# A change to a kernel

A Trainium2 kernel in raw Bass. Each change is traced through the code before it is run; then its result is given, and at the end why.

## The inputs

From the reference program:

~~~python
D_MODEL = 1024
BATCH = 1
SEQ = 256
DEPTH = 1
DEC_BATCH = 1
DEC_SEQ = 1024
PAST_LEN = 128
HEAD_DIM = 64
MIX_WIDTH = D_MODEL
ATTN_WIDTH = MIX_WIDTH // 2
GMLP_WIDTH = MIX_WIDTH - ATTN_WIDTH
N_ATTN_HEADS = ATTN_WIDTH // HEAD_DIM
N_GMLP_GROUPS = GMLP_WIDTH // HEAD_DIM
IN_PROJ_WIDTH = 3 * ATTN_WIDTH + 2 * GMLP_WIDTH
GMLP_CHUNK = 128
DILATED_BRANCHES = ((128, 1), (512, 4), (2048, 16))
ATTN_BLOCK = 64
N_REL_BUCKETS = 32
REL_MAX_DISTANCE = 1024
N_EXPERTS = 16
EC_CAPACITY_FACTOR = 2
D_FF_EXPERT = 2816
DEEPNORM_ALPHA = (2 * DEPTH) ** 0.25
DEEPNORM_BETA = (8 * DEPTH) ** -0.25
LN_EPS = 1e-5
kernel_name = 'hybrid_dilated_attn_gmlp_ec_moe_encoder'
_drawn_inputs = setup_inputs
def setup_inputs(seed: int = 0) -> dict:
    key = jax.random.key(seed)
    ks = jax.random.split(key, 20)
    f32 = jnp.float32
    nrm = lambda k, shape, s: jax.random.normal(k, shape, f32) * s
    return {
        'x_prompt': nrm(ks[0], (BATCH, SEQ, D_MODEL), 1.0),
        'x_sample': nrm(ks[1], (DEC_BATCH, DEC_SEQ, D_MODEL), 1.0),
        'rel_bias_table': nrm(ks[2], (N_REL_BUCKETS, N_ATTN_HEADS), 0.5),
        'w_in': nrm(ks[3], (DEPTH, D_MODEL, IN_PROJ_WIDTH), D_MODEL ** -0.5),
        'b_in': nrm(ks[4], (DEPTH, IN_PROJ_WIDTH), 0.02),
        'gmlp_ln_g': 1.0 + nrm(ks[5], (DEPTH, GMLP_WIDTH), 0.02),
        'gmlp_ln_b': nrm(ks[6], (DEPTH, GMLP_WIDTH), 0.02),
        'gmlp_w_s': nrm(ks[7], (DEPTH, N_GMLP_GROUPS, GMLP_CHUNK, GMLP_CHUNK), GMLP_CHUNK ** -0.5),
        'gmlp_b_s': 1.0 + nrm(ks[8], (DEPTH, N_GMLP_GROUPS, GMLP_CHUNK), 0.02),
        'w_out': nrm(ks[9], (DEPTH, MIX_WIDTH, D_MODEL), MIX_WIDTH ** -0.5 * DEEPNORM_BETA),
        'ln1_g': 1.0 + nrm(ks[10], (DEPTH, D_MODEL), 0.02),
        'ln1_b': nrm(ks[11], (DEPTH, D_MODEL), 0.02),
        'w_router': nrm(ks[12], (DEPTH, D_MODEL, N_EXPERTS), D_MODEL ** -0.5),
        'w_gate': nrm(ks[13], (DEPTH, N_EXPERTS, D_MODEL, D_FF_EXPERT), D_MODEL ** -0.5),
        'w_up': nrm(ks[14], (DEPTH, N_EXPERTS, D_MODEL, D_FF_EXPERT), D_MODEL ** -0.5),
        'w_down': nrm(ks[15], (DEPTH, N_EXPERTS, D_FF_EXPERT, D_MODEL), D_FF_EXPERT ** -0.5 * DEEPNORM_BETA),
        'ln2_g': 1.0 + nrm(ks[16], (DEPTH, D_MODEL), 0.02),
        'ln2_b': nrm(ks[17], (DEPTH, D_MODEL), 0.02),
    }
def setup_inputs(seed=0):
    import zlib
    import numpy as np
    out = dict(_drawn_inputs(seed))
    spreads = {}
    factors = {'b_in': 4.726,
     'gmlp_ln_g': 28.297,
     'gmlp_ln_b': 29.089,
     'gmlp_b_s': 32.613,
     'ln1_b': 2.676,
     'ln2_g': 8.137,
     'ln2_b': 8.21,
     'rel_bias_table': 5.874,
     'ln1_g': 2.688}
    for name, (base, spread) in spreads.items():
        noise = np.random.default_rng([zlib.crc32(name.encode()), seed]).standard_normal(out[name].shape)
        drawn = base * np.exp(spread * noise) if base else spread * noise
        out[name] = __import__('jax').numpy.asarray(drawn.astype(out[name].dtype))
    for name, factor in factors.items():
        out[name] = (out[name] * factor).astype(out[name].dtype)
    return out
~~~

## The kernel

This version passes the check below. Parts that the changes do not touch are left out, as marked.

~~~python
import math
from contextlib import ExitStack
import numpy as np
import concourse.bass as bass
from concourse import mybir
F32 = mybir.dt.float32
F32R = mybir.dt.float32r
U32 = mybir.dt.uint32
ALU = mybir.AluOpType
ACT = mybir.ActivationFunctionType
AX_X = mybir.AxisListType.X
P = 128
D = 1024
KT = D // P
L_PROMPT, L_SAMPLE = 256, 1024
TOKENS = L_PROMPT + L_SAMPLE
TILES = TOKENS // P
PT = L_PROMPT // P
HEADS, HD = 8, 64
AW = HEADS * HD
E_IN = 5 * AW
EXPERTS, FF = 16, 2816
FT = FF // P
CAP_P, CAP_S = 2 * L_PROMPT // EXPERTS, 2 * L_SAMPLE // EXPERTS
SLOTS = CAP_S + CAP_P
ALPHA = 2.0 ** 0.25
EPS = 1e-5
N_BUCKETS, MAX_DIST = 32, 1024
REL = 2 * L_SAMPLE
BIAS_W = L_SAMPLE - P + L_SAMPLE
MASKED = -1e30
CHUNK = 512
CHUNKS = [(c, min(CHUNK, FF - c)) for c in range(0, FF, CHUNK)]
NC = len(CHUNKS)
GU_UNITS = 44
UNITS = GU_UNITS + FT
RING = 20
SPLIT = 6
W_COLS = 256
UW = 1024
QUARTER = 256
FIN_RING = 4
def chunk_of(u):
    c = min(u // 8, NC - 1)
    nk = UW // CHUNKS[c][1]
    pair = (u - 8 * c) // 2
    return c, range(nk * pair, nk * pair + nk), u % 2
BATCH_ENDS = [11, 23, 35, 43, 55, 65]
NB = len(BATCH_ENDS)
FIRST_OF_BATCH = {end - (end - ([-1] + BATCH_ENDS)[i]) + 1: i for i, end in enumerate(BATCH_ENDS)}
CHUNK_END = [8 * c + 7 for c in range(NC - 1)] + [GU_UNITS - 1]
SHORT_BATCH = [min(i for i, b in enumerate(BATCH_ENDS) if b >= end) for end in CHUNK_END]
TURN_AT = [19, 27, 31, 39, 47, 51]
XS_TURN_AT = 55
LAST_SHORT_AT = 60
FIRST_UNITS = 5
FIN_AT = [16, 20, 25, 29, 34, 38, 43, 47, 52, 56]
# ... lines 58 to 70 left out
def build(nc, a, outs):
# ... lines 72 to 74 left out
    x1_d = nc.dram_tensor("x1_rows", (TOKENS, D), F32, kind="Internal").ap()
    acc_d = nc.dram_tensor("acc_rows", (TOKENS, D), F32, kind="Internal").ap()
    rel_d = nc.dram_tensor("rel_bias", (HEADS, REL), F32, kind="Internal").ap()
    def token_rows(prompt, sample, t):
        return prompt[0, t * P:(t + 1) * P, :] if t < PT else sample[0, (t - PT) * P:(t - PT + 1) * P, :]
    with ExitStack() as ctx:
        def sem(name):
            return ctx.enter_context(nc.semaphore(name))
        psum = ctx.enter_context(nc.psum_tensor("banks", [P, 8, 512], F32))
        HI, LO = 0, 1
        def place(name, start, *shape, dt=F32):
            with ExitStack() as alone:
                if start:
                    alone.enter_context(nc.sbuf_tensor(name + "_below", [P, start], F32))
                return alone.enter_context(nc.sbuf_tensor(name, [P, *shape], dt))[(slice(None),) * (1 + len(shape))]
# ... lines 90 to 104 left out
        kT = place("kT", 46848, 4, TOKENS)
# ... lines 106 to 108 left out
        gln_g, gln_b = gln[:, 0, :], gln[:, 1, :]
        def q_tile(et):
            return qT_first[:, et, :] if et < 3 else qT_last[:, 0, :]
        relT = place("relT", 0, 2, BIAS_W)
        scored = place("scored", 3840, 2, L_SAMPLE)
        probs = [place(f"probs{i}", at, L_SAMPLE) for i, at in enumerate((5888, 6912, 7936, 30976))]
        probsT = [place(f"probsT{i}", at, KT, P) for i, at in enumerate((8960, 9984, 29952, 18688))]
        q_parts = place("q_parts", 11008, 2, TOKENS, dt=F32R)
        k_high = place("k_high", 13568, 2, TOKENS, dt=F32R)
# ... lines 118 to 181 left out
        den = place("den", 52784, 8)
        rden = place("rden", 52800, 2)
# ... lines 184 to 187 left out
        s_wh, s_wl, s_xh = sem("win_high"), sem("win_low"), sem("x_high")
        s_oh, s_ol, s_ch = sem("wout_high"), sem("wout_low"), sem("catT_high")
        s_ident, s_table1 = sem("ident_ready"), sem("table_one")
        s_job = sem("job_done")
        s_free = {"act": sem("freed_by_act"), "dve": sem("freed_by_dve")}
        s_rel_out, s_relT = sem("rel_stored"), [sem(f"relT_in{i}") for i in range(2)]
        s_gelu = sem("gelu_done")
        s_stat, s_rstd, s_vn = sem("stats_done"), sem("rstd_ready"), sem("vn_ready")
        s_pool = sem("pool_chain")
        s_dch = sem("dve_chain")
        s_bq = sem("bq_scaled")
        s_qk, s_scored, s_probs = sem("qk_done"), sem("scored"), sem("probs_ready")
        s_soft = sem("probs_normalised")
        s_pt, s_ptc, s_pv, s_att = sem("probsT_done"), sem("probsT_copied"), sem("pv_done"), sem("att_out")
        s_wout, s_ln1, s_xa = sem("wout_in"), sem("ln1_in"), [sem(f"x_again{i}") for i in range(2)]
        s_sh, s_sl = sem("first_head_high"), sem("first_head_low")
        s_kq, s_rest = sem("qk_high"), sem("qk_rest")
        s_dup = [[sem(f"parts_in{i}{j}") for j in range(2)] for i in range(2)]
        s_catTc, s_mix = sem("catT_copied"), sem("mix_done")
        s_res = sem("resid_done")
        s_x1, s_ax1, s_x1st = sem("x1_ready"), sem("ax1_ready"), [sem(f"x1_stored{i}") for i in range(2)]
        s_x1T, s_x1Tc, s_log = sem("x1T_done"), sem("x1T_copied"), sem("logits_done")
        s_wr0, s_addup, s_lp, s_lpc = sem("router_zeros"), sem("sum_of_four_ready"), sem("logit_parts_done"), sem("logit_parts_copied")
        s_smx, s_sexp, s_aff, s_affT, s_affTc = (sem("logit_max"), sem("logit_exp"), sem("aff_ready"),
                                                 sem("affT_done"), sem("affT_copied"))
# ... lines 213 to 225 left out
        AHEAD = 2
# ... lines 227 to 234 left out
        CH = [(0, 512), (512, 512), (1024, 256)]
        BLOCKS = [("gv", 4 * AW), ("gu", 3 * AW), ("v", 2 * AW), ("k", AW), ("q", 0)]
        WUNITS = [(name, half, c + half * W_COLS) for name, c in BLOCKS for half in range(AW // W_COLS)]
# ... lines 238 to 251 left out
        unit_jobs = [1 + max(n for n, j in enumerate(jobs) if j[0] == name and
                             (j[1][0] // 2 == half if name in ("q", "k", "gu") else j[1][0] == half))
                     for name, half, _ in WUNITS]
        units = [(h, g, qt) for h in range(HEADS) for g in range(2)
                 for qt in range(PT if g == 0 else TILES - PT)]
        NU = len(units)
        glen = (L_PROMPT, L_SAMPLE)
        HU = NU // HEADS
        PIECES = [(0, L_PROMPT), (L_PROMPT, L_SAMPLE)]
        NP = NU // 2
        HIGH_STEPS = [(what, piece) for piece in range(2) for what in ("k", "q")]
        HIGH_AT = {0: (0, 1), 1: (2,), 2: (3,)}
        REST_STEPS = [(what, c) for what, c in (("q", 0), ("k", 0))] + \
                     [(what, c) for what in ("k", "q") for c in range(L_PROMPT, TOKENS, L_PROMPT)]
        REST_OF_PIECE = [{"q": 1, "k": 2}, {"k": 6, "q": 10}]
        PARTS_IN = 5 * 16
        def halves(h):
            return slice(HD * (h % 2), HD * (h % 2) + HD), slice(HD - HD * (h % 2), 2 * HD - HD * (h % 2))
        def again_tiles(h, piece):
            c0, cn = PIECES[piece]
            first = c0 // P + (c0 // P + 1 - h % 2) % 2
            return first // 2, slice(first, (c0 + cn) // P, 2)
        def by_tiles(t):
            return t.rearrange("p (t c) -> p t c", c=P)
        gtile = (0, PT)
        def tile_at(i):
            return (i + PT) % TILES
        def pair(e, c):
            first = (7 * e + c) % 3 * 2
            return first, first + 1
        def short_bank(e, c):
            return 6 + (7 * e + c) % 2
        def xs_banks(e):
            return *pair(e - 1, NC - 2), pair(e - 1, NC - 1)[1], short_bank(e - 1, NC - 1)
        block = ctx.enter_context(nc.Block())
        def unit_src(e, u):
            if u < GU_UNITS:
                c, ks, kind = chunk_of(u)
                c0, n = CHUNKS[c]
                return (w_gate, w_up)[kind][e, ks[0] * P:(ks[-1] + 1) * P, c0:c0 + n].rearrange("(k p) f -> p k f", p=P)
            return w_down[e, (u - GU_UNITS) * P:(u - GU_UNITS + 1) * P, :]
        def unit_dst(n):
            if n % UNITS < GU_UNITS:
                return raw[:, n % RING, :].rearrange("p (k f) -> p k f", k=len(chunk_of(n % UNITS)[1]))
            return raw[:, n % RING, :]
        @block.sync
        def _(sp):
            def load_win(n):
                if n >= 2:
                    sp.wait_ge(s_wl, n - 1)
                c = WUNITS[n][2]
                sp.dma_start(win_raw[:, n % 2], w_in[:, c:c + W_COLS].rearrange("(k p) f -> p k f", p=P)).then_inc(s_win[n % 2], 16)
# ... lines 304 to 323 left out
            sp.wait_ge(s_free["dve"], freed[rel_jobs[-1]])
            sp.dma_start(rel_d[:, :], rel_bias[0:HEADS, :]).then_inc(s_rel_out, 16)
            for n in range(3, len(WUNITS)):
                load_win(n)
            sp.wait_ge(s_job, len(jobs))
            sp.wait_ge(s_rel_out, 16)
            def load_relT(h):
                if h >= 2:
                    sp.wait_ge(s_scored, 10 * (h - 1))
                src = bass.AP(tensor=rel_d.tensor, offset=h * REL, ap=[[1, P], [1, BIAS_W]])
                sp.dma_start(relT[:, h % 2, :], src).then_inc(s_relT[h % 2], 16)
            load_relT(0)
            load_relT(1)
# ... lines 337 to 340 left out
            def load_x(t):
                if t >= 2:
                    sp.wait_ge(s_res, t - 1)
                sp.dma_start(x_again[:, t % 2], token_rows(a["x_prompt"], a["x_sample"], tile_at(t))).then_inc(s_xa[t % 2], 16)
            def copy_parts(h, piece):
                here, there = halves(h)
                slot, (c0, cn) = h % 2, PIECES[piece]
                cols, done = slice(c0, c0 + cn), s_dup[h % 2][piece]
                first, tiles = again_tiles(h, piece)
                n = cn // P // 2
                sp.wait_ge(s_kq, len(HIGH_STEPS) * (h - 1) + HIGH_STEPS.index(("k", piece)) + 1)
                sp.dma_start(k_high[there, slot, cols].bitcast(F32), k_high[here, slot, cols].bitcast(F32)).then_inc(done, 16)
                sp.wait_ge(s_kq, len(HIGH_STEPS) * (h - 1) + HIGH_STEPS.index(("q", piece)) + 1)
                sp.dma_start(by_tiles(q_again[slot][there, :].bitcast(F32))[:, first:first + n, :],
                             by_tiles(q_parts[here, slot, :].bitcast(F32))[:, tiles, :]).then_inc(done, 16)
                for what in REST_OF_PIECE[piece]:
                    sp.wait_ge(s_rest, len(REST_STEPS) * (h - 1) + REST_OF_PIECE[piece][what])
# ... lines 358 to 403 left out
            def job(name):
                n = jn[0]
                assert jobs[n][0] == name
                if n >= 8:
                    eng, c = jobs[n - 8][2], freed[n - 8]
                    if c > waited[eng]:
                        pe.wait_ge(s_free[eng], c)
                        waited[eng] = c
                jn[0] += 1
                return psum[:, n % 8, :], jobs[n][1]
            def three_parts(out, w_of, x_of, first, last_one):
                for n, (wp, xp) in enumerate(((HI, HI), (HI, LO), (LO, HI))):
                    last = nc.tensor.matmul(out, w_of(wp), x_of(xp), start=first and n == 0, stop=last_one and n == 2)
                return last
            def turn_x(t):
                pe.wait_ge(s_x[t], 16)
                for i in range(2):
                    bank, _ = job("xT")
                    for k in range(4):
                        last = nc.tensor.transpose(bank[:, k * P:(k + 1) * P], x_rows[:, t, (4 * i + k) * P:(4 * i + k + 1) * P], ident)
                    last.then_inc(s_job, 1)
            def rows_unit(name, w, t):
                bank, _ = job(name)
                for k in range(KT):
                    last = three_parts(bank[:, 0:W_COLS], lambda p: x_parts[:, p, k, t * P:(t + 1) * P],
                                       lambda p: w[:, p, k, :], k == 0, k == KT - 1)
                last.then_inc(s_job, 1)
# ... lines 431 to 501 left out
            def turn_probs(m):
                pe.wait_ge(s_soft, m + 1)
                if m >= 1:
                    pe.wait_ge(s_ptc, m)
                for kt in range(glen[units[m][1]] // P):
                    last = nc.tensor.transpose(psum[:, 4 + kt // 4, kt % 4 * P:(kt % 4 + 1) * P],
                                               probs[m % 4][:, kt * P:(kt + 1) * P], ident)
                last.then_inc(s_pt, 1)
            def values(r):
                h, g, _ = units[2 * r]
                nk = glen[g] // P
                pe.wait_ge(s_ptc, 2 * r + 2)
                if r >= 2:
                    pe.wait_ge(s_att, 2 * r - 2)
                for kt in range(nk):
                    for i in range(2):
                        last = nc.tensor.matmul(psum[HD * i:HD * i + HD, 6 + r % 2, 0:P],
                                                v_rows[:, gtile[g] + kt, h * HD:(h + 1) * HD], probsT[(2 * r + i) % 4][:, kt, :],
                                                start=kt == 0, stop=kt == nk - 1)
                last.then_inc(s_pv, 2)
# ... lines 522 to 549 left out
            def x1_transposes(t):
                pe.wait_ge(s_x1, t + 1)
                for k in range(KT):
                    last = nc.tensor.transpose(psum[:, 6 + k // 4, k % 4 * P:(k % 4 + 1) * P], x1[:, t % 2, k * P:(k + 1) * P], ident)
                last.then_inc(s_x1T, 1)
            def logit_parts(t):
                pe.wait_ge(s_x1Tc, t + 1)
                if t >= 1:
                    pe.wait_ge(s_affTc, t)
                for j in range(2):
                    for g in range(4):
                        last = nc.tensor.matmul(psum[32 * g:32 * g + 32, 1, 0:P], wr[:, 2 * g + j, :], x1T[:, t % 2, 2 * g + j, :],
                                                start=j == 0, stop=j == 1)
                last.then_inc(s_lp, 1)
            def logits(t):
                pe.wait_ge(s_lpc, t + 1)
                nc.tensor.matmul(psum[:, 1, 0:EXPERTS], lpart, addup, start=True, stop=True).then_inc(s_log, 1)
            def aff_transpose(t):
                pe.wait_ge(s_aff, t + 1)
                if t >= 1:
                    pe.wait_ge(s_affTc, t)
                nc.tensor.transpose(psum[:, 1, 0:P], aff[:, t % 2, :], ident).then_inc(s_affT, 1)
# ... lines 572 to 590 left out
            def xs_transposes(e):
                banks = xs_banks(e)
                pe.wait_ge(s_gath, 16 * (e + 1))
                for k in range(KT):
                    last = nc.tensor.transpose(psum[:, banks[k // 4], k % 4 * P:(k % 4 + 1) * P], xs[:, k * P:(k + 1) * P], ident)
                last.then_inc(s_xsT, 1)
                if e % 4 == 0:
                    pe.wait_ge(s_gath_p, 16 * (e // 4 + 1))
                    for k in range(KT):
                        last = nc.tensor.transpose(psum[:, banks[2 + k // 4], k % 4 * P:(k % 4 + 1) * P], xs_p[:, k * P:(k + 1) * P], ident)
                    last.then_inc(s_xsTp, 1)
# ... lines 602 to 641 left out
            def hidden_transposes(e, c):
                C, n = e * NC + c, CHUNKS[c][1]
                gate_bank, up_bank = pair(e, c)
                pe.wait_ge(s_mul, C + 1)
                pe.wait_ge(s_mul_p, C + 1)
                for i in range(n // P):
                    nc.tensor.transpose(psum[:, gate_bank, i * P:(i + 1) * P], hid[:, c % 2, i * P:(i + 1) * P], ident)
                nc.tensor.transpose(psum[0:n // 4, up_bank, 0:P], hid_p[:, c % 2, 0:n // 4], ident).then_inc(s_hT, 1)
# ... lines 650 to 662 left out
            def short_down(e, end):
                first = BATCH_ENDS[BATCH_ENDS.index(end) - 1] + 1 - GU_UNITS
                if first == 0:
                    pe.wait_ge(s_mul_p, e * NC + NC - 1)
                pe.wait_ge(s_hp, e * NC + (end - GU_UNITS) // 4 + 1)
                for f in range(first, end - GU_UNITS + 1):
                    for g in range(4):
                        last = nc.tensor.matmul(psum[32 * g:32 * g + 32, short_bank(e, NC), 0:QUARTER], h_short[:, f, :],
                                                raw[:, (e * UNITS + GU_UNITS + f) % RING, g * QUARTER:(g + 1) * QUARTER],
                                                start=f == 0, stop=f == FT - 1)
                last.then_inc(s_raw, 1)
# ... lines 674 to 695 left out
        def _(act):
            act.dma_start(rowb, a["b_in"][0:1, 4 * AW:5 * AW].to_broadcast([P, AW])).then_inc(s_rowb, 16)
            act.dma_start(table[0:N_BUCKETS, :], a["rel_bias_table"]).then_inc(s_rel_in, 16)
            def split_win(u):
                act.wait_ge(s_win[u % 2], 16 * (u // 2 + 1))
                if u >= 2:
                    act.wait_ge(s_job, unit_jobs[u - 2])
                nc.scalar.copy(win_parts[:, HI, u % 2], win_raw[:, u % 2]).then_inc(s_wh, 1)
            split_win(0)
            gel, unit = 0, 2
            for n, (name, arg, eng) in enumerate(jobs):
# ... lines 707 to 735 left out
                elif name == "ws":
                    nc.scalar.copy(wsT[:, arg], bank.rearrange("p (g q) -> p g q", q=P)).then_inc(s_free["act"], 1)
                else:
                    et, c = arg
# ... lines 740 to 746 left out
                    nc.scalar.activation(dst, bank[:, 0:cn], ACT.Identity, bias=b,
                                         scale=-(HD ** -0.5) if name == "q" else 1.0).then_inc(s_free["act"], 1)
            def first_high(piece):
                (c0, cn), (here, there) = PIECES[piece], halves(0)
                cols = slice(c0, c0 + cn)
                first, tiles = again_tiles(0, piece)
                n = cn // P // 2
                nc.scalar.copy(k_high[here, 0, cols], kT[here, 0, cols]).then_inc(s_sh, 1)
                nc.scalar.copy(q_parts[here, 0, cols], q_tile(0)[here, cols]).then_inc(s_sh, 1)
                nc.scalar.copy(k_high[there, 0, cols], kT[here, 0, cols]).then_inc(s_sh, 1)
                nc.scalar.copy(by_tiles(q_again[0][there, :])[:, first:first + n, :],
                               by_tiles(q_tile(0)[here, :])[:, tiles, :]).then_inc(s_sh, 1)
            def split_high(h, step):
                what, piece = HIGH_STEPS[step]
                c0, cn = PIECES[piece]
                here, cols = halves(h)[0], slice(c0, c0 + cn)
                if h >= 2 and step == 0:
                    act.wait_ge(s_qk, HU * (h - 1))
                src = (q_tile(h // 2) if what == "q" else kT[:, h // 2, :])[here, cols]
                nc.scalar.copy((q_parts if what == "q" else k_high)[here, h % 2, cols], src).then_inc(s_kq, 1)
            def probs_copy(m):
                act.wait_ge(s_pt, m + 1)
                if m >= 4:
                    act.wait_ge(s_pv, (m - 4) // 2 * 2 + 2)
                nk = glen[units[m][1]] // P
                src = psum[:, 4:6, :].rearrange("p b (k c) -> p (b k) c", c=P)[:, 0:nk, :]
                nc.scalar.copy(probsT[m % 4][:, 0:nk, :], src).then_inc(s_ptc, 1)
            def exponent(n):
                L = glen[units[n][1]]
                act.wait_ge(s_scored, n + 1)
                if n >= 4:
                    act.wait_ge(s_pt, n - 3)
                nc.scalar.activation(probs[n % 4][:, 0:L], scored[:, n % 2, 0:L], ACT.Exp, bias=nmx[:, n % 4:n % 4 + 1],
                                     scale=-1.0, accum_out=den[:, n % 8:n % 8 + 1]).then_inc(s_probs, 1)
            act.wait_ge(s_free["act"], sum(e == "act" for _, _, e in jobs))
            act.wait_ge(s_job, len(jobs))
            for piece in range(2):
                first_high(piece)
            for p in range(NP + 1):
                h, i = divmod(p, NP // HEADS)
                if p >= 1:
                    probs_copy(2 * p - 2)
                if p < NP:
                    exponent(2 * p)
                if h + 1 < HEADS:
                    for step in HIGH_AT.get(i, ()):
                        split_high(h + 1, step)
                if p >= 1:
                    probs_copy(2 * p - 1)
                if p < NP:
                    exponent(2 * p + 1)
            def cat_copy(t):
                if t >= 2:
                    act.wait_ge(s_mix, t - 1)
                tokens = slice(tile_at(t) * P, (tile_at(t) + 1) * P)
                nc.scalar.copy(catT[:, HI, t % 2, 0:4], attT[:, :, tokens])
                nc.scalar.copy(catT[:, HI, t % 2, 4:8], gmT[:, :, tokens]).then_inc(s_ch, 1)
            act.wait_ge(s_att, NU)
            act.wait_ge(s_wout, 16)
            cat_copy(0)
            for k in range(KT):
                nc.scalar.copy(wout_hi[:, k, :], wout[:, k, :]).then_inc(s_oh, 1)
            for t in range(TILES + 2):
                if t >= 2:
                    m = t - 2
                    act.wait_ge(s_lp, m + 1)
                    if m >= 1:
                        act.wait_ge(s_log, m)
                    nc.scalar.copy(lpart, psum[:, 1, 0:P]).then_inc(s_lpc, 1)
                    act.wait_ge(s_smx, m + 1)
                    if m >= 2:
# ... lines 818 to 822 left out
                if 1 <= t <= TILES:
# ... lines 824 to 829 left out
                    if m >= 2:
                        act.wait_ge(s_lp, m - 1)
                    nc.scalar.copy(x1T[:, m % 2], psum[:, 6:8, :].rearrange("p b (k c) -> p (b k) c", c=P)).then_inc(s_x1Tc, 1)
            def xs_copy(e):
                act.wait_ge(s_xsT, e + 1)
                banks = xs_banks(e)
                for b in range(2):
                    nc.scalar.copy(xs_parts[:, HI, 4 * b:4 * b + 4, :], psum[:, banks[b], :].rearrange("p (k c) -> p k c", k=4)).then_inc(s_xsH, 1)
                if e % 4 == 0:
                    act.wait_ge(s_xsTp, e // 4 + 1)
                    for b in range(2):
                        last = nc.scalar.copy(xs_short[:, 4 * b:4 * b + 4, :], psum[:, banks[2 + b], :].rearrange("p (k c) -> p k c", k=4))
                    last.then_inc(s_xsP, 1)
            def silu(e, c):
                n = CHUNKS[c][1]
                act.wait_ge(s_unit, e * UNITS + CHUNK_END[c] + 1)
                if e * NC + c >= 2:
                    act.wait_ge(s_mul, e * NC + c - 1)
                nc.scalar.activation(sg[:, c % 2, 0:n], psum[:, pair(e, c)[0], 0:n], ACT.Silu).then_inc(s_silu, 1)
            def silu_short(e, c):
                n4 = CHUNKS[c][1] // 4
                act.wait_ge(s_raw, e * NB + SHORT_BATCH[c] + 1)
                if e * NC + c >= 2:
                    act.wait_ge(s_mul_p, e * NC + c - 1)
                nc.scalar.activation(sg_p[:, c % 2, 0:n4], psum[:, short_bank(e, c), 0:n4], ACT.Silu).then_inc(s_silu_p, 1)
            def hidden_high(e, c):
                f0, nf = CHUNKS[c][0] // P, CHUNKS[c][1] // P
                gate_bank, up_bank = pair(e, c)
                act.wait_ge(s_hT, e * NC + c + 1)
                nc.scalar.copy(h_parts[:, HI, f0:f0 + nf, :], psum[:, gate_bank, 0:nf * P].rearrange("p (f s) -> p f s", s=P)).then_inc(s_hh, 1)
                if nf == 4:
                    nc.scalar.copy(h_short[:, f0:f0 + 4, :],
                                   psum[:, up_bank, 0:P].rearrange("p (f s) -> p f s", s=CAP_P)).then_inc(s_hp, 1)
                else:
                    quarters = psum[0:64, up_bank, 0:P].rearrange("p (f i s) -> p f i s", i=2, s=CAP_P)
                    nc.scalar.copy(h_short[0:64, f0:f0 + 2, :], quarters[:, :, 0, :])
                    nc.scalar.copy(h_short[64:P, f0:f0 + 2, :], quarters[:, :, 1, :]).then_inc(s_hp, 1)
            def ys_rows(e):
                act.wait_ge(s_unit, e * UNITS + UNITS)
                if e:
                    act.wait_ge(s_scat, e * 32)
                for half in range(2):
                    nc.scalar.activation(ys[:, 512 * half:512 * half + 512], psum[:, pair(e, NC)[half], :], ACT.Copy, scale=gates[:, 0, e:e + 1])
            def ys_short(e):
                act.wait_ge(s_raw, e * NB + NB)
                nc.scalar.activation(ys_p, psum[:, short_bank(e, NC), 0:QUARTER], ACT.Copy, scale=gates[:, 1, e:e + 1]).then_inc(s_ys, 1)
            def normalise(i):
                act.wait_ge(s_frs, i + 1)
                nc.scalar.activation(fin[i % FIN_RING], fin[i % FIN_RING], ACT.Identity,
                                     bias=nmr[:, i:i + 1], scale=rstd[:, i:i + 1]).then_inc(s_norm, 1)
            def store(i):
                act.wait_ge(s_fin, i + 1)
                act.dma_start(token_rows(out_prompt, out_sample, i), fin[i % FIN_RING]).then_inc(s_out[i % FIN_RING], 16)
            def unit_high(n):
                act.wait_ge(s_unit_in[n % RING], 16 * (n // RING + 1))
                if n >= SPLIT:
                    act.wait_ge(s_unit, n - SPLIT + 1)
                nc.scalar.copy(w_parts[:, HI, n % SPLIT, :], raw[:, n % RING, :]).then_inc(s_hi, 1)
# ... lines 888 to 914 left out
        def _(dve):
            chain = [0]
            def link(ins):
                chain[0] += 1
                ins.then_inc(s_dch, 1)
                dve.wait_ge(s_dch, chain[0])
            nc.vector.memset(table[N_BUCKETS:N_BUCKETS + 1, :], 1.0).then_inc(s_table1, 1)
            def gmlp_stats(t):
                dve.wait_ge(s_gelu, TILES + t + 1)
                if t:
                    dve.wait_ge(s_stat, t)
                link(nc.vector.bn_stats(stats[:, 0, :], vn[:, t, :]))
                nc.vector.bn_aggr(mv[:, t, :], stats[:, 0, :]).then_inc(s_stat, 1)
            def gmlp_norm(t):
                dve.wait_ge(s_rstd, t + 1)
                link(nc.vector.scalar_tensor_tensor(vn[:, t, :], vn[:, t, :], mv[:, t, 0:1], gln_g, ALU.subtract, ALU.mult))
                nc.vector.scalar_tensor_tensor(vn[:, t, :], vn[:, t, :], rstd[:, t:t + 1], gln_b, ALU.mult, ALU.add).then_inc(s_vn, 1)
            def low(out, whole, high):
                return nc.vector.tensor_tensor(out, whole, high.bitcast(F32), ALU.subtract)
            def split_win(u):
                dve.wait_ge(s_wh, u + 1)
                low(win_parts[:, LO, u % 2], win_raw[:, u % 2], win_parts[:, HI, u % 2]).then_inc(s_wl, 1)
            split_win(0)
            nat, unit = 0, 2
            for n, (name, arg, eng) in enumerate(jobs):
# ... lines 940 to 983 left out
                elif name == "v":
# ... lines 985 to 988 left out
                    done(nc.vector.tensor_tensor(v_rows[:, t, cols], bank[:, 0:W_COLS], v_bias[:, cols], ALU.add))
            def first_low(piece):
                (c0, cn), (here, there) = PIECES[piece], halves(0)
                cols = slice(c0, c0 + cn)
                dve.wait_ge(s_sh, 4 * piece + 1)
                low(k_low[here, 0, cols], kT[here, 0, cols], k_high[here, 0, cols]).then_inc(s_sl, 1)
                dve.wait_ge(s_sh, 4 * piece + 2)
                low(q_parts[there, 0, cols], q_tile(0)[here, cols], q_parts[here, 0, cols]).then_inc(s_sl, 1)
                low(k_low[there, 0, cols], kT[here, 0, cols], k_high[here, 0, cols]).then_inc(s_sl, 1)
            def add_bias(n):
                h, g, qt = units[n]
                L = glen[g]
                dve.wait_ge(s_qk, n // 2 * 2 + 2)
                if n >= 2:
                    dve.wait_ge(s_probs, n - 1)
                if g == 0 and qt == 0:
                    dve.wait_ge(s_relT[h % 2], 16 * (h // 2 + 1))
                hi = qt * P + L_SAMPLE - 1
                lo = hi - (L - 1)
                bias = relT[:, h % 2, lo:hi + 1][:, ::-1]
                src = psum[:, 2 * (n % 2):2 * (n % 2) + 2, :].rearrange("p b c -> p (b c)")[:, 0:L]
                nc.vector.tensor_tensor_reduce(out=scored[:, n % 2, 0:L], in0=src, in1=bias, scale=1.0, scalar=3e38,
                                               op0=ALU.add, op1=ALU.min, accum_out=nmx[:, n % 4:n % 4 + 1]).then_inc(s_scored, 1)
            def normalise_probs(m):
                pr = probs[m % 4][:, 0:glen[units[m][1]]]
                dve.wait_ge(s_probs, m + 1)
                if m >= 2:
                    dve.wait_ge(s_soft, m - 1)
                link(nc.vector.reciprocal(rden[:, m % 2:m % 2 + 1], den[:, m % 8:m % 8 + 1]))
                nc.vector.tensor_scalar(pr, pr, rden[:, m % 2:m % 2 + 1], None, ALU.mult).then_inc(s_soft, 1)
            def attended(m):
                h, g, qt = units[m]
                t0 = (gtile[g] + qt) * P
                dve.wait_ge(s_pv, m // 2 * 2 + 2)
                nc.vector.tensor_copy(attT[HD * (h % 2):HD * (h % 2) + HD, h // 2, t0:t0 + P],
                                      psum[HD * (m % 2):HD * (m % 2) + HD, 6 + m // 2 % 2, 0:P]).then_inc(s_att, 1)
            dve.wait_ge(s_job, len(jobs))
            for piece in range(2):
                first_low(piece)
            nc.vector.memset(wr, 0.0).then_inc(s_wr0, 1)
            for p in range(NP + 2):
                if p < NP:
                    add_bias(2 * p)
                if 1 <= p <= NP:
                    normalise_probs(2 * p - 1)
                if p < NP:
                    add_bias(2 * p + 1)
                    normalise_probs(2 * p)
                if p >= 2:
                    attended(2 * p - 4)
                    attended(2 * p - 3)
            def cat_low(t):
                dve.wait_ge(s_ch, t + 1)
                tokens = slice(tile_at(t) * P, (tile_at(t) + 1) * P)
                low(catT[:, LO, t % 2, 0:4], attT[:, :, tokens], catT[:, HI, t % 2, 0:4])
                low(catT[:, LO, t % 2, 4:8], gmT[:, :, tokens], catT[:, HI, t % 2, 4:8]).then_inc(s_catTc, 1)
            def layer_norm_1(t):
                dve.wait_ge(s_mix, t + 1)
                dve.wait_ge(s_xa[t % 2], 16 * (t // 2 + 1))
                r = resid[:, t % 2]
# ... lines 1049 to 1063 left out
                if t >= 2:
                    dve.wait_ge(s_x1st[t % 2], 32 * (t // 2))
                    dve.wait_ge(s_ax1, t - 1)
                    dve.wait_ge(s_x1T, t - 1)
                nc.vector.scalar_tensor_tensor(x1[:, t % 2], r, rstd[:, t:t + 1], ln1_b, ALU.mult, ALU.add).then_inc(s_x1, 1)
            def link_res(ins, t):
                ins.then_inc(s_res, 1)
                dve.wait_ge(s_res, t + 1)
            def soft_max(t):
                dve.wait_ge(s_log, t + 1)
                if t:
                    dve.wait_ge(s_smx, t)
                link(nc.vector.reduce_max(lmx, psum[:, 1, 0:EXPERTS], AX_X))
                nc.vector.tensor_scalar(smx[:, t % 2:t % 2 + 1], lmx, -1.0, None, ALU.mult).then_inc(s_smx, 1)
            def soft_norm(t):
                dve.wait_ge(s_sexp, t + 1)
                if t >= 2:
                    dve.wait_ge(s_affT, t - 1)
                dve.wait_ge(s_aff, t) if t else dve.wait_ge(s_att, NU)
                link(nc.vector.reciprocal(rden[:, 0:1], ssum[:, t % 2:t % 2 + 1]))
                nc.vector.tensor_scalar(aff[:, t % 2, 0:EXPERTS], aff_e[:, t % 2], rden[:, 0:1], None, ALU.mult).then_inc(s_aff, 1)
            def aff_copy(t):
                dve.wait_ge(s_affT, t + 1)
                half, col = divmod(t, 4)
                dst = aff_a[32 * half:32 * half + EXPERTS, col * P:(col + 1) * P]
                nc.vector.tensor_copy(dst, psum[0:EXPERTS, 1, 0:P]).then_inc(s_affTc, 1)
# ... lines 1090 to 1104 left out
            def top_round(i, rows):
                cur, nxt = lists[i % 2], lists[(i + 1) % 2]
                v8 = top_val[0:rows, 8 * i:8 * i + 8]
                link(nc.vector.max(v8, cur[0:rows, :]))
                nc.vector.max_index(top_idx[0:rows, 8 * i:8 * i + 8], v8, cur[0:rows, :])
                link(nc.vector.match_replace(nxt[0:rows, :], v8, cur[0:rows, :], -1.0))
            LONG = TILES - PT
# ... lines 1112 to 1162 left out
            def xs_low(e):
                for b in range(2):
                    ks = slice(4 * b, 4 * b + 4)
                    dve.wait_ge(s_xsH, 2 * e + b + 1)
                    low(xs_parts[:, LO, ks, :], psum[:, xs_banks(e)[b], :].rearrange("p (k c) -> p k c", k=4), xs_parts[:, HI, ks, :]).then_inc(s_xsL, 1)
            def hidden(e, c):
                n = CHUNKS[c][1]
                dve.wait_ge(s_silu, e * NC + c + 1)
                dve.wait_ge(s_unit, e * UNITS + CHUNK_END[c] + 1)
                if e * NC + c >= 2:
                    dve.wait_ge(s_hT, e * NC + c - 1)
                up = psum[:, pair(e, c)[0], n:2 * n] if c == NC - 1 else psum[:, pair(e, c)[1], 0:n]
                nc.vector.tensor_tensor(hid[:, c % 2, 0:n], sg[:, c % 2, 0:n], up, ALU.mult).then_inc(s_mul, 1)
            def hidden_short(e, c):
                n4 = CHUNKS[c][1] // 4
                dve.wait_ge(s_silu_p, e * NC + c + 1)
                if e * NC + c >= 2:
                    dve.wait_ge(s_hT, e * NC + c - 1)
                nc.vector.tensor_tensor(hid_p[:, c % 2, 0:n4], sg_p[:, c % 2, 0:n4], psum[:, short_bank(e, c), n4:2 * n4], ALU.mult).then_inc(s_mul_p, 1)
            def hidden_low(e, c):
                f0, nf = CHUNKS[c][0] // P, CHUNKS[c][1] // P
                dve.wait_ge(s_hh, e * NC + c + 1)
                low(h_parts[:, LO, f0:f0 + nf, :], psum[:, pair(e, c)[0], 0:nf * P].rearrange("p (f s) -> p f s", s=P),
                    h_parts[:, HI, f0:f0 + nf, :]).then_inc(s_hid, 1)
            def final_stats(i):
                t = fin[i % FIN_RING]
                dve.wait_ge(s_acc[i % FIN_RING], 16 * (i // FIN_RING + 1))
                if i:
                    dve.wait_ge(s_fst, i)
                for j in range(2):
                    ins = nc.vector.bn_stats(fin_stats[:, j, :], t[:, j * 512:(j + 1) * 512])
                link(ins)
                nc.vector.bn_aggr(mv[:, i, :], fin_stats).then_inc(s_fst, 1)
            def final_affine(i):
                if i == 0:
                    dve.wait_ge(s_ln2, 32)
                dve.wait_ge(s_norm, i + 1)
                t = fin[i % FIN_RING]
                link(nc.vector.tensor_tensor(t, t, ln2_g, ALU.mult))
                nc.vector.tensor_tensor(t, t, ln2_b, ALU.add).then_inc(s_fin, 1)
# ... lines 1203 to 1222 left out
            def last_stats(rows, count, mv_t):
                for j in range(2):
                    ins = nc.vector.bn_stats(fin_stats[0:count, j, :], rows[0:count, j * 512:(j + 1) * 512])
                link(ins)
                link(nc.vector.bn_aggr(mv_t, fin_stats[0:count]))
                dve.sem_inc(s_fst, 1)
            def last_norm(rows, count, g, ready):
                r = rows[0:count, :]
                link(nc.vector.scalar_tensor_tensor(r, r, mv[0:count, g, 0:1], ln2_g[0:count], ALU.subtract, ALU.mult))
                dve.wait_ge(s_frs, ready)
                nc.vector.scalar_tensor_tensor(r, r, rstd[0:count, g:g + 1], ln2_b[0:count], ALU.mult, ALU.add).then_inc(s_lfin, 1)
            dve.wait_ge(s_rows15, 32)
            dve.wait_ge(s_fst, TILES)
# ... lines 1236 to 1254 left out
        def _(pool):
            chain = [0]
            def link(ins):
                chain[0] += 1
                ins.then_inc(s_pool, 1)
                pool.wait_ge(s_pool, chain[0])
            nc.gpsimd.memset(ident, 0.0).then_inc(s_ident, 1)
            link(nc.gpsimd.memset(half_neg, -0.5))
            pool.wait_ge(s_ident, 1)
            nc.gpsimd.affine_select(out=ident, in_=ident, compare_op=ALU.not_equal, fill=1.0, base=0,
                                    pattern=[[-1, P]], channel_multiplier=1).then_inc(s_ident, 1)
            def rstds(lo, hi):
                for n in range(lo, hi):
                    t = n % TILES
                    pool.wait_ge(s_stat, n + 1)
                    if n:
                        pool.wait_ge(s_rstd, n)
                    link(nc.gpsimd.tensor_scalar(veps, mv[:, t, 1:2], EPS, None, ALU.add))
                    nc.gpsimd.tensor_tensor(rstd[:, t:t + 1], veps, half_neg, ALU.pow).then_inc(s_rstd, 1)
            rstds(0, TILES)
            def take_high_away(h, step):
                what, c0 = REST_STEPS[step]
                here, cols = halves(h)[0], slice(c0, c0 + L_PROMPT)
                pool.wait_ge(s_kq, len(HIGH_STEPS) * (h - 1) + HIGH_STEPS.index((what, int(c0 > 0))) + 1)
                whole = (q_tile(h // 2) if what == "q" else kT[:, h // 2, :])[here, cols]
                high = (q_parts if what == "q" else k_high)[here, h % 2, cols]
                nc.gpsimd.tensor_tensor(whole, whole, high.bitcast(F32), ALU.subtract).then_inc(s_rest, 1)
            for h in range(1, HEADS):
                for step in range(len(REST_STEPS)):
                    take_high_away(h, step)
            rstds(TILES, 2 * TILES)
            acc_q = acc_d.rearrange("t (q c) -> (t q) c", q=4)
            def rows_at(g, e, count):
                return bass.IndirectOffsetOnAxis(ap=idx[0:count, g, e:e + 1], axis=0)
            def gather(e):
                pool.indirect_dma_start(xs, None, x1_d, rows_at(0, e, P)).then_inc(s_gath, 16)
                if e % 4 == 0:
                    if e == 0:
                        pool.wait_ge(s_idx, 1)
                    pool.indirect_dma_start(xs_p, None, x1_d,
                                            bass.IndirectOffsetOnAxis(ap=idx_four[:, e // 4:e // 4 + 1], axis=0)).then_inc(s_gath_p, 16)
            for i in range(2):
                pool.wait_ge(s_x1st[i], 32 * (TILES // 2))
            pool.wait_ge(s_idx_long, 1)
            gather(0)
            pool.wait_ge(s_xsT, 1)
            gather(1)
            for e in range(EXPERTS - 1):
                pool.wait_ge(s_ys, e + 1)
                pool.indirect_dma_start(acc_d, rows_at(0, e, P), ys, None, compute_op=ALU.add).then_inc(s_scat, 16)
                pool.indirect_dma_start(acc_q, rows_at(2, e, P), ys_p, None, compute_op=ALU.add).then_inc(s_scat, 16)
                pool.wait_ge(s_scat, e * 32 + 32)
                pool.wait_ge(s_xsT, e + 2)
                if e < EXPERTS - 2:
                    gather(e + 2)
            pool.indirect_dma_start(xs, None, acc_d, rows_at(0, EXPERTS - 1, P)).then_inc(s_rows15, 16)
            pool.indirect_dma_start(rows_p, None, acc_q, rows_at(2, EXPERTS - 1, P)).then_inc(s_rows15, 16)
            def fetch(i):
                pool.dma_start(fin[i % FIN_RING], acc_d[i * P:(i + 1) * P, :]).then_inc(s_acc[i % FIN_RING], 16)
            def final_rstd(n, t, rows):
                pool.wait_ge(s_fst, n + 1)
                if n:
                    pool.wait_ge(s_frs, n)
                link(nc.gpsimd.tensor_scalar(veps[0:rows], mv[0:rows, t, 1:2], EPS, None, ALU.add))
                return nc.gpsimd.tensor_tensor(rstd[0:rows, t:t + 1], veps[0:rows], half_neg[0:rows], ALU.pow)
            for i in range(FIN_RING):
                fetch(i)
            for i in range(TILES):
                link(final_rstd(i, i, P))
                nc.gpsimd.tensor_scalar(nmr[:, i:i + 1], mv[:, i, 0:1], rstd[:, i:i + 1], -1.0, ALU.mult, ALU.mult).then_inc(s_frs, 1)
                if 2 <= i < TILES - FIN_RING + 2:
                    pool.wait_ge(s_out[(i - 2) % FIN_RING], 16 * ((i - 2) // FIN_RING + 1))
                    fetch(i - 2 + FIN_RING)
            final_rstd(TILES, 1, CAP_P).then_inc(s_frs, 1)
            for i in range(FIN_RING):
                pool.wait_ge(s_out[i], 16 * ((TILES - i + FIN_RING - 1) // FIN_RING))
            pool.wait_ge(s_lfin, 1)
            pool.indirect_dma_start(out_prompt[0], rows_at(1, EXPERTS - 1, CAP_P), xs_p[0:CAP_P, :], None).then_inc(s_res15, 16)
            final_rstd(TILES + 1, 0, CAP_S).then_inc(s_frs, 1)
            pool.wait_ge(s_lfin, 2)
            pool.indirect_dma_start(out_sample[0], bass.IndirectOffsetOnAxis(ap=out_idx[:, 0:1], axis=0), xs, None).then_inc(s_res15, 16)
            pool.wait_ge(s_res15, 32)
NAMES = ["x_prompt", "x_sample", "rel_bias_table", "w_in", "b_in", "gmlp_ln_g", "gmlp_ln_b", "gmlp_w_s", "gmlp_b_s",
         "w_out", "ln1_g", "ln1_b", "w_router", "w_gate", "w_up", "w_down", "ln2_g", "ln2_b"]
def kernel(**inputs):
# ... lines 1340 to 1344 left out
    for name in NAMES + list(constants):
        x = constants[name] if name in constants else np.ascontiguousarray(inputs[name])
        arrays["in_" + name] = x
        aps[name] = nc.dram_tensor("in_" + name, x.shape, mybir.dt.from_np(x.dtype), kind="ExternalInput").ap()
    outs = [nc.dram_tensor(n, (1, length, D), F32, kind="ExternalOutput").ap()
# ... lines 1350 to 1354 left out
~~~

## The check

Each version is built for the chip and then run in the instruction-level simulator with its race detector on. The run must end, and the outputs must be finite and agree with the reference within bounds. A version can fail by a data race, a semaphore race, a deadlock, NaN or inf, wrong values, a read of memory that it has not written, or a refusal by the build. The simulator fills memory that was never written with NaN and refuses most reads of bytes that still belong to an earlier tile.

## Change 1, to the kernel above

~~~diff
--- before.py
+++ after.py
@@ -197,7 +197,7 @@
         s_dch = sem("dve_chain")
         s_bq = sem("bq_scaled")
         s_qk, s_scored, s_probs = sem("qk_done"), sem("scored"), sem("probs_ready")
-        s_soft = sem("probs_normalised")
+        s_soft, s_rden = sem("probs_normalised"), sem("one_over_den")
         s_pt, s_ptc, s_pv, s_att = sem("probsT_done"), sem("probsT_copied"), sem("pv_done"), sem("att_out")
         s_wout, s_ln1, s_xa = sem("wout_in"), sem("ln1_in"), [sem(f"x_again{i}") for i in range(2)]
         s_sh, s_sl = sem("first_head_high"), sem("first_head_low")
@@ -261,6 +261,7 @@
         NP = NU // 2
         HIGH_STEPS = [(what, piece) for piece in range(2) for what in ("k", "q")]
         HIGH_AT = {0: (0, 1), 1: (2,), 2: (3,)}
+        REST_AT = {1: (0, 1), 2: (2, 3, 4), 3: (5, 6, 7), 4: (8, 9)}
         REST_STEPS = [(what, c) for what, c in (("q", 0), ("k", 0))] + \
                      [(what, c) for what in ("k", "q") for c in range(L_PROMPT, TOKENS, L_PROMPT)]
         REST_OF_PIECE = [{"q": 1, "k": 2}, {"k": 6, "q": 10}]
@@ -756,14 +757,6 @@
                 nc.scalar.copy(k_high[there, 0, cols], kT[here, 0, cols]).then_inc(s_sh, 1)
                 nc.scalar.copy(by_tiles(q_again[0][there, :])[:, first:first + n, :],
                                by_tiles(q_tile(0)[here, :])[:, tiles, :]).then_inc(s_sh, 1)
-            def split_high(h, step):
-                what, piece = HIGH_STEPS[step]
-                c0, cn = PIECES[piece]
-                here, cols = halves(h)[0], slice(c0, c0 + cn)
-                if h >= 2 and step == 0:
-                    act.wait_ge(s_qk, HU * (h - 1))
-                src = (q_tile(h // 2) if what == "q" else kT[:, h // 2, :])[here, cols]
-                nc.scalar.copy((q_parts if what == "q" else k_high)[here, h % 2, cols], src).then_inc(s_kq, 1)
             def probs_copy(m):
                 act.wait_ge(s_pt, m + 1)
                 if m >= 4:
@@ -783,14 +776,10 @@
             for piece in range(2):
                 first_high(piece)
             for p in range(NP + 1):
-                h, i = divmod(p, NP // HEADS)
                 if p >= 1:
                     probs_copy(2 * p - 2)
                 if p < NP:
                     exponent(2 * p)
-                if h + 1 < HEADS:
-                    for step in HIGH_AT.get(i, ()):
-                        split_high(h + 1, step)
                 if p >= 1:
                     probs_copy(2 * p - 1)
                 if p < NP:
@@ -1009,13 +998,19 @@
                 src = psum[:, 2 * (n % 2):2 * (n % 2) + 2, :].rearrange("p b c -> p (b c)")[:, 0:L]
                 nc.vector.tensor_tensor_reduce(out=scored[:, n % 2, 0:L], in0=src, in1=bias, scale=1.0, scalar=3e38,
                                                op0=ALU.add, op1=ALU.min, accum_out=nmx[:, n % 4:n % 4 + 1]).then_inc(s_scored, 1)
-            def normalise_probs(m):
-                pr = probs[m % 4][:, 0:glen[units[m][1]]]
+            def reciprocal_den(m):
                 dve.wait_ge(s_probs, m + 1)
                 if m >= 2:
                     dve.wait_ge(s_soft, m - 1)
-                link(nc.vector.reciprocal(rden[:, m % 2:m % 2 + 1], den[:, m % 8:m % 8 + 1]))
-                nc.vector.tensor_scalar(pr, pr, rden[:, m % 2:m % 2 + 1], None, ALU.mult).then_inc(s_soft, 1)
+                nc.vector.reciprocal(rden[:, m % 2:m % 2 + 1], den[:, m % 8:m % 8 + 1]).then_inc(s_rden, 1)
+            def split_high(h, step):
+                what, piece = HIGH_STEPS[step]
+                c0, cn = PIECES[piece]
+                here, cols = halves(h)[0], slice(c0, c0 + cn)
+                if h >= 2 and step == 0:
+                    dve.wait_ge(s_qk, HU * (h - 1))
+                src = (q_tile(h // 2) if what == "q" else kT[:, h // 2, :])[here, cols]
+                nc.vector.tensor_copy((q_parts if what == "q" else k_high)[here, h % 2, cols], src).then_inc(s_kq, 1)
             def attended(m):
                 h, g, qt = units[m]
                 t0 = (gtile[g] + qt) * P
@@ -1027,13 +1022,17 @@
                 first_low(piece)
             nc.vector.memset(wr, 0.0).then_inc(s_wr0, 1)
             for p in range(NP + 2):
+                h, i = divmod(p, NP // HEADS)
                 if p < NP:
                     add_bias(2 * p)
                 if 1 <= p <= NP:
-                    normalise_probs(2 * p - 1)
+                    reciprocal_den(2 * p - 1)
                 if p < NP:
                     add_bias(2 * p + 1)
-                    normalise_probs(2 * p)
+                    reciprocal_den(2 * p)
+                if h + 1 < HEADS:
+                    for step in HIGH_AT.get(i, ()):
+                        split_high(h + 1, step)
                 if p >= 2:
                     attended(2 * p - 4)
                     attended(2 * p - 3)
@@ -1272,16 +1271,32 @@
                     link(nc.gpsimd.tensor_scalar(veps, mv[:, t, 1:2], EPS, None, ALU.add))
                     nc.gpsimd.tensor_tensor(rstd[:, t:t + 1], veps, half_neg, ALU.pow).then_inc(s_rstd, 1)
             rstds(0, TILES)
-            def take_high_away(h, step):
+            def take_high_away(h, step, norms):
                 what, c0 = REST_STEPS[step]
                 here, cols = halves(h)[0], slice(c0, c0 + L_PROMPT)
                 pool.wait_ge(s_kq, len(HIGH_STEPS) * (h - 1) + HIGH_STEPS.index((what, int(c0 > 0))) + 1)
+                pool.wait_ge(s_soft, norms)
                 whole = (q_tile(h // 2) if what == "q" else kT[:, h // 2, :])[here, cols]
                 high = (q_parts if what == "q" else k_high)[here, h % 2, cols]
                 nc.gpsimd.tensor_tensor(whole, whole, high.bitcast(F32), ALU.subtract).then_inc(s_rest, 1)
-            for h in range(1, HEADS):
-                for step in range(len(REST_STEPS)):
-                    take_high_away(h, step)
+            def rest_before(m):
+                h, i = divmod((m + 1) // 2, NP // HEADS)
+                return min(h, HEADS - 1) * len(REST_STEPS) + (sum(len(REST_AT.get(j, ())) for j in range(i)) if h < HEADS - 1 else 0)
+            def normalise_probs(m):
+                pr = probs[m % 4][:, 0:glen[units[m][1]]]
+                pool.wait_ge(s_rden, m + 1)
+                if rest_before(m):
+                    pool.wait_ge(s_rest, rest_before(m))
+                nc.gpsimd.tensor_scalar(pr, pr, rden[:, m % 2:m % 2 + 1], None, ALU.mult).then_inc(s_soft, 1)
+            for p in range(NP + 1):
+                h, i = divmod(p, NP // HEADS)
+                if p >= 1:
+                    normalise_probs(2 * p - 1)
+                if p < NP:
+                    normalise_probs(2 * p)
+                if h + 1 < HEADS:
+                    for step in REST_AT.get(i, ()):
+                        take_high_away(h + 1, step, min(2 * p + 1, NU))
             rstds(TILES, 2 * TILES)
             acc_q = acc_d.rearrange("t (q c) -> (t q) c", q=4)
             def rows_at(g, e, count):
~~~

### Trace

1. The hunks in order.
- Adds semaphore `s_rden`.
- Adds `REST_AT`, ten steps spread over i = 1..4.
- Removes `split_high` from ScalarE, with its `s_qk` wait and `s_kq` increment.
- Removes its calls from the ScalarE loop.
- VectorE: `normalise_probs` becomes `reciprocal_den` (writes `rden`, increments `s_rden`, no `link`); `split_high` arrives as `tensor_copy` into `q_parts`/`k_high`, incrementing `s_kq`.
- VectorE loop calls both.
- GpSimd: `take_high_away` gains a wait on `s_soft`; the multiply on `probs` moves here, waits on `s_rden` and `s_rest`, increments `s_soft`; the two kinds are interleaved.

2. Numbers. NU = 8 × 10 = 80, HU = 10, NP = 40, NP // HEADS = 5, len(REST_STEPS) = 2 + 2×4 = 10, len(HIGH_STEPS) = 4. `REST_AT` holds 2+3+3+2 = 10 steps, indices 0..9 in order, so `s_rest` counts as before and ends at 70. `s_kq` ends at 28 with steps 0,1 at i=0, 2 at i=1, 3 at i=2.

3. Increment order of `s_rden` and `s_soft`. VectorE order: p=0 gives m=0; p=1 gives 1, 2; p=40 gives 79. GpSimd runs the same sequence. Each semaphore has one incrementing engine. Can two GpSimd increments of `s_soft` be in flight together? At p=1 norm(1) and norm(2) are adjacent, and norm(2) waits `s_rden` ≥ 3 and no `s_soft`. Reciprocal(2) waits `s_soft` ≥ 1 only. They touch `probs[1]` and `probs[2]`, `rden` columns 1 and 0. The Trainium skill, "GPSIMD Engine Reference", states that each core takes every instruction on its own 16 partitions in turn and that completion needs all eight cores; norm(1) therefore completes no later than norm(2), and value m+1 means norm(m) done.

4. `rden` and `den`. Is column m%2 overwritten while norm(m−2) reads it? `dve.wait_ge(s_soft, m - 1)` means norms 0..m−2 finished. Read after write: `pool.wait_ge(s_rden, m + 1)`. `den[:, m % 8]` is rewritten by exponent(m+8), which waits `s_pt` ≥ m+5; transpose m+4 waited `s_soft` ≥ m+5, which follows `s_rden` ≥ m+5. The later `soft_norm(0)` write of `rden[:, 0:1]` waits `s_att` ≥ 80, which follows values(39), `s_ptc` ≥ 80, `s_pt`, `s_soft` ≥ 80. All three orders are carried by semaphores.

5. `probs`. Exponent(m) writes it, reciprocal(m) waits `s_probs` ≥ m+1, norm(m) waits `s_rden`; TensorE waits `s_soft` ≥ m+1; exponent(m+4) waits `s_pt` ≥ m+1. All operands of the GpSimd multiply are F32 in SBUF, all 128 partitions, no PSUM. The same engine already issues a pointer scalar in `tensor_scalar(nmr..., rstd[:, i:i + 1], ...)`, and here `rden` is a placed SBUF column.

6. `rest_before`. m=1,2: index 1, i=1, sum over j=0 is 0, no wait. m=3: i=2, value 2; two takes were issued at p=1. m=9: h=1, i=0, value 10. m=69: index 35, h=7, value 70. m=79: h=8, min gives 70. Each value equals the takes issued earlier on the same queue. `norms` at p=1 is 3, and norms 0,1,2 precede it. These self-waits are always met.

7. Deadlock, GpSimd against VectorE. Take step 0 ("q",0) of head h needs `s_kq` ≥ 4(h−1)+2, issued at i=0; steps 2..5 ("k", c>0) need +3, issued at i=1, taken at i=2,3; steps 6..9 need +4, issued at i=2, taken at i=3,4. Every split lies in an earlier trip. VectorE reciprocal(2p) needs norm(2p−2), from GpSimd trip p−1, ahead of that trip's takes. Reciprocal(2p+1) needs norm(2p−1), behind the takes of trip p−1, which need splits of trips ≤ p−2. No cycle between these two.

8. Deadlock through TensorE. add_bias(10) at p=5 waits `s_qk` ≥ 12, the head-1 prompt scores, which need `s_rest` ≥ 2 (GpSimd trip 1). add_bias(12) at p=6 needs `s_rest` ≥ 10, GpSimd trip 4, behind norm(8). Norm(8) needs exponent(8), which on ScalarE follows probs_copy(6), so TensorE must issue turn_probs(6) before stalling on head-1 sample scores (pair 6). Whether pair 6 is issued before turn_probs(6) depends on the TensorE loop. Banks 0..3 hold one pair, so pair 6 needs add_bias(11), which needs `s_probs` ≥ 10; exponent(9) follows probs_copy(7), so passing code already places turn_probs(7) before pair 6. Norm(8) needs nothing later. For pair 5: the same reasoning puts it after exponent(7), well past norm(2). `scores` and the rest of `copy_parts` are left out.

9. Reads of the moved `split_high`. It reads `q_tile(h // 2)` and `kT[:, h // 2, :]`. Who writes them? The ScalarE evacuation `nc.scalar.activation(dst, bank[:, 0:cn], ACT.Identity, ... if name == "q" ...).then_inc(s_free["act"], 1)`. On ScalarE the split sat behind `act.wait_ge(s_free["act"], sum(...))`. On VectorE the printed waits are `s_job` and `s_sh`. `first_low` waits `s_sh` ≥ 4·piece+2; those increments come from `first_high`, issued after that same `s_free["act"]` wait. So all projections are complete before VectorE passes `first_low(0)`, and the read is ordered. GpSimd modifies `whole` in place only after its `s_kq` wait, and on partition half `here` of its own head; head h+1 in the same tile uses the other half.

10. Writes of `split_high`. Head 1 writes slot 1, partitions 64..127, at p=0. `q_parts` at 11008 spans 2560 columns, `k_high` 13568..16128; these regions alias earlier-phase tensors whose placements are left out. Earlier users on TensorE are covered by `dve.wait_ge(s_job, len(jobs))`, on ScalarE by step 9. Earlier VectorE users precede `first_low`, which itself writes `q_parts`; add_bias and reciprocal intervene with waits chained from `s_sl`. For h ≥ 2, `s_qk` ≥ 10(h−1) covers the scores of head h−2; at p=5, add_bias(10) already waited for 12. DMAs and takes of head h−2 that read slot h%2 precede those scores through `s_rest` and `s_dup`, as `copy_parts` shows. Steps 2 and 3 come later on the same queue behind the same wait.

11. Neighbours on VectorE. Splits 0 and 1 write different tensors and read none of what reciprocal(2p) or `attended` write. Removing `link` drops a self-wait after each reciprocal. Did anything lean on it? `scored[:, n % 2]` and `nmx` rewrites are behind `s_probs` ≥ n−1. `attT` slices are disjoint. `chain` counts only calls made, so later values shift consistently.

12. Legality and value of the F32R copy. VectorE already writes F32R outputs through `low` into `q_parts` and `k_low`; `tensor_copy` from F32 into F32R, same start partition in and out, is a single-source form. How VectorE rounds to float32r, the Trainium skill does not say. The residual is computed as whole minus the stored high bits, so high plus low stays equal to whole under any rounding. The shared port pair only blocks for one instruction.

13. Weighing. No certain fault was found. Open points are the unseen TensorE order, argued from the bank reuse in step 8, and a builder objection to the F32R copy. The riskiest new access is VectorE's read of `kT` and `q_tile`, closed by `dve.wait_ge(s_sh, 4 * piece + 1)` chained to ScalarE's `s_free["act"]` wait. The forecast is a pass.

Verdict before the run: it passes the check (chance of passing: 73 in 100).

### Result

The version passed the check. It also gave the right result on a Trainium2 chip.

## Why change 1 passed

A near version failed with a data race:

~~~text
RaceCondition: Serialization hazard (Pool instruction with Q7 core 4 reading SBUF partitions 64-79 then Pool instruction with Q7 core 0 reading SBUF partitions 64-79): the earlier instruction is Pool instruction #31 and engine Pool is only synchronized with Pool instructions through #29 when the current instruction issues; two Q7 cores both reading, or both writing, the same 16 SBUF partitions at the same time can corrupt data and hang the Pool engine (seen on trn2 hardware). Make the Pool engine wait for the earlier instruction's completion before it issues the current one.
Earlier instruction:
[cut]
~~~

From that version to this one:

~~~diff
--- before.py
+++ after.py
@@ -1272,14 +1272,20 @@
                     nc.gpsimd.tensor_tensor(rstd[:, t:t + 1], veps, half_neg, ALU.pow).then_inc(s_rstd, 1)
             rstds(0, TILES)
-            def take_high_away(h, step):
+            def take_high_away(h, step, norms):
                 what, c0 = REST_STEPS[step]
                 here, cols = halves(h)[0], slice(c0, c0 + L_PROMPT)
                 pool.wait_ge(s_kq, len(HIGH_STEPS) * (h - 1) + HIGH_STEPS.index((what, int(c0 > 0))) + 1)
+                pool.wait_ge(s_soft, norms)
                 whole = (q_tile(h // 2) if what == "q" else kT[:, h // 2, :])[here, cols]
                 high = (q_parts if what == "q" else k_high)[here, h % 2, cols]
                 nc.gpsimd.tensor_tensor(whole, whole, high.bitcast(F32), ALU.subtract).then_inc(s_rest, 1)
+            def rest_before(m):
+                h, i = divmod((m + 1) // 2, NP // HEADS)
+                return min(h, HEADS - 1) * len(REST_STEPS) + (sum(len(REST_AT.get(j, ())) for j in range(i)) if h < HEADS - 1 else 0)
             def normalise_probs(m):
                 pr = probs[m % 4][:, 0:glen[units[m][1]]]
                 pool.wait_ge(s_rden, m + 1)
+                if rest_before(m):
+                    pool.wait_ge(s_rest, rest_before(m))
                 nc.gpsimd.tensor_scalar(pr, pr, rden[:, m % 2:m % 2 + 1], None, ALU.mult).then_inc(s_soft, 1)
             for p in range(NP + 1):
@@ -1291,5 +1297,5 @@
                 if h + 1 < HEADS:
                     for step in REST_AT.get(i, ()):
-                        take_high_away(h + 1, step)
+                        take_high_away(h + 1, step, min(2 * p + 1, NU))
             rstds(TILES, 2 * TILES)
             acc_q = acc_d.rearrange("t (q c) -> (t q) c", q=4)
~~~

The weakest place is the GpSimd queue, where the change interleaves instructions of different partition spans. `normalise_probs` works on all 128 partitions from start 0, so core 4 serves partitions 64-79. `take_high_away(h + 1, ...)` with odd head has `here` = partitions 64..127; Q7 cores are counted from the operand's start partition, so core 0 serves 64-79.

The rule comes from the message: two Q7 cores both reading, or both writing, the same 16 partitions at once can corrupt data and hang the engine on trn2, even when the tensors differ. The Trainium skill, "GPSIMD Engine Reference", adds that consecutive Pool instructions are no barrier between cores.

The message shows core 4 then core 0 on 64-79. Among the printed GpSimd instructions only the takes of odd heads start at partition 64, so the later instruction is such a take and the earlier one spans 128 partitions. The first such pair is norm(2) followed by the first take at p=1, head 1. The gap from #29 to #31 fits it: norm(2) waits `s_rden` ≥ 3, behind `s_soft` ≥ 1, so only norm(0), two instructions earlier, is known to be complete. In the near version that take waited only on `s_kq`, which VectorE raises.

`pool.wait_ge(s_soft, norms)` closes it: `norms` = 2p+1 = 3 at p=1, all norms issued so far. The reverse order is closed by `pool.wait_ge(s_rest, rest_before(m))`: norm(3) waits for 2, both takes of p=1; a version lacking only this wait is not run. Adjacent norms, and adjacent takes of one head, keep the same core map. The original kernel ran the norms on VectorE, so no norm stood beside the takes on GpSimd.

The trace in hindsight. The trace reached the pass without its real cause. Step 6 counted `rest_before` (0, 2, 10, 70, 70) and `norms` = 3 correctly, but treated them only as self-waits that are "always met"; they are the lines that prevent the Q7 core hazard. Step 13 named VectorE's read of `kT` and `q_tile` as "the riskiest new access"; the near version shows the risk was the 64-partition take beside the 128-partition norm.

Step 3's premise, that each core takes every instruction on its own 16 partitions, holds for the norms, which start at partition 0, but not for the takes of odd heads. Steps 8 and 10 rested on left-out lines (`scores`, the TensorE loop, part of `copy_parts`, the placements). The result settles both open doubts: no deadlock through TensorE, and the F32R `tensor_copy` builds and gave right values on the chip.

To carry over. When a change puts GpSimd instructions with different start partitions next to each other, work out which Q7 core serves each 16 partitions, counting from the operand's start. Where the cores differ, check for a wait on the earlier instruction's completion in both orders, even if the tensors are unrelated.
